# A change to a kernel

A Trainium2 kernel in raw Bass. Each change is traced through the code before it is run; then its result is given, and at the end why.

## The inputs

From the reference program:

~~~python
D_MODEL = 1024
BATCH = 1
SEQ = 1024
DEPTH = 1
DEC_BATCH = 8
DEC_SEQ = 16
PAST_LEN = 512
CHUNK = 64
RMS_EPS = 1e-6
L2_EPS = 1e-6
A_HEADS = 8
A_HEAD_DIM = 64
A_WIDTH = A_HEADS * A_HEAD_DIM
A_PREV_CHUNKS = 8
A_REACH = A_PREV_CHUNKS * CHUNK
A_BAND = A_REACH + CHUNK
MAX_REL = 128
B_HEADS = 4
B_DK = 128
B_DV = 128
B_KW = B_HEADS * B_DK
B_VW = B_HEADS * B_DV
B_CONV_CH = 2 * B_KW + B_VW
CONV_WIDTH = 4
D_FF = 4 * D_MODEL
IN_SPLIT_SIZES = (A_WIDTH, A_WIDTH, A_WIDTH, B_CONV_CH, B_VW, B_HEADS, B_HEADS, D_MODEL, D_MODEL)
IN_COLS = sum(IN_SPLIT_SIZES)
kernel_name = "hybrid_chunkband_attn_gated_deltanet_step"
_drawn_inputs = setup_inputs
def setup_inputs(seed: int = 0) -> dict:
    key = jax.random.key(seed)
    ks = jax.random.split(key, 24)
    f32 = jnp.float32
    cache_len = min(A_REACH, PAST_LEN)
    def nrm(k, shape, scale):
        return jax.random.normal(k, shape, f32) * scale
    def gain(k, shape):
        return 1.0 + 0.02 * jax.random.normal(k, shape, f32)
    return {
        'x_prompt': nrm(ks[0], (BATCH, SEQ, D_MODEL), 1.0),
        'x_sample': nrm(ks[1], (DEC_BATCH, DEC_SEQ, D_MODEL), 1.0),
        'cache_attn_k': nrm(ks[2], (DEPTH, DEC_BATCH, cache_len, A_HEADS, A_HEAD_DIM), 1.0),
        'cache_attn_v': nrm(ks[3], (DEPTH, DEC_BATCH, cache_len, A_HEADS, A_HEAD_DIM), 1.0),
        'state_conv': nrm(ks[4], (DEPTH, DEC_BATCH, CONV_WIDTH - 1, B_CONV_CH), 1.0),
        'state_delta': nrm(ks[5], (DEPTH, DEC_BATCH, B_HEADS, B_DK, B_DV), B_DK ** -0.5),
        'norm_mix_pre': gain(ks[6], (DEPTH, D_MODEL)),
        'w_in': nrm(ks[7], (DEPTH, D_MODEL, IN_COLS), D_MODEL ** -0.5),
        'rel_bias': nrm(ks[8], (DEPTH, A_HEADS, 2 * MAX_REL + 1), 0.2),
        'conv_w': nrm(ks[9], (DEPTH, CONV_WIDTH, B_CONV_CH), CONV_WIDTH ** -0.5),
        'a_log': jnp.log(jax.random.uniform(ks[10], (DEPTH, B_HEADS), f32, 1.0, 16.0)),
        'dt_bias': nrm(ks[11], (DEPTH, B_HEADS), 0.1),
        'delta_norm_w': gain(ks[12], (DEPTH, B_DV)),
        'w_proj_a': nrm(ks[13], (DEPTH, A_WIDTH, D_MODEL), A_WIDTH ** -0.5),
        'w_proj_b': nrm(ks[14], (DEPTH, B_VW, D_MODEL), B_VW ** -0.5),
        'w_out': nrm(ks[15], (DEPTH, D_MODEL, D_MODEL), D_MODEL ** -0.5),
        'norm_mix_post': gain(ks[16], (DEPTH, D_MODEL)),
        'norm_mlp_pre': gain(ks[17], (DEPTH, D_MODEL)),
        'w_up': nrm(ks[18], (DEPTH, D_MODEL, D_FF), D_MODEL ** -0.5),
        'w_down': nrm(ks[19], (DEPTH, D_FF, D_MODEL), D_FF ** -0.5),
        'norm_mlp_post': gain(ks[20], (DEPTH, D_MODEL)),
    }
def setup_inputs(seed=0):
    import zlib
    import numpy as np
    out = dict(_drawn_inputs(seed))
    spreads = {}
    factors = {'dt_bias': 3.915,
     'delta_norm_w': 37.28,
     'norm_mix_post': 10.265,
     'norm_mlp_pre': 37.399,
     'norm_mlp_post': 64.425,
     'rel_bias': 6.114,
     'cache_attn_k': 3.377}
    for name, (base, spread) in spreads.items():
        noise = np.random.default_rng([zlib.crc32(name.encode()), seed]).standard_normal(out[name].shape)
        drawn = base * np.exp(spread * noise) if base else spread * noise
        out[name] = __import__('jax').numpy.asarray(drawn.astype(out[name].dtype))
    for name, factor in factors.items():
        out[name] = (out[name] * factor).astype(out[name].dtype)
    return out
~~~

## The kernel

This version passes the check below. Parts that the changes do not touch are left out, as marked.

~~~python
import math
from contextlib import ExitStack
import concourse.bass as bass
from concourse import mybir
ALU = mybir.AluOpType
ACT = mybir.ActivationFunctionType
AX = mybir.AxisListType
F32 = mybir.dt.float32
F32R = mybir.dt.float32r
P = 128
D = 1024
DC = D // P
TP = 1024
NB, TS = 8, 16
T = TP + NB * TS
NT = T // P
NPT = TP // P
TG, NTG = 384, T // 384
AH, AD = 8, 64
AW = AH * AD
# ... lines 21 to 25 left out
CC = CONV // P
FF = 4 * D
# ... lines 28 to 38 left out
    shape = list(a.shape)
    shape[at] = n
# ... lines 41 to 43 left out
def sems(env, tag, *names):
    made = [env.nc.alloc_semaphore(name=f"{tag}_{n}") for n in names]
    env.sems += made
    return made
# ... lines 48 to 50 left out
    env.sems = []
def weight_pipe(env, tag, memory):
    w = Env()
    w.raw, w.hi, w.lo = memory
# ... lines 55 to 82 left out
def stage_norm_in(env):
# ... lines 84 to 90 left out
    with ExitStack() as c:
# ... lines 92 to 114 left out
        def split(act, g):
            act.wait_ge(gained, g + 1)
            act.activation(out_of(env.x_hi, g), h[:, g % HRING, :, :], ACT.Copy).then_inc(hi_made, 1)
# ... lines 118 to 131 left out
        def _(sp):
# ... lines 133 to 155 left out
        def _(act):
# ... lines 157 to 174 left out
        def _(dve):
# ... lines 176 to 198 left out
        def _(pool):
# ... lines 200 to 221 left out
        def _(pe):
# ... lines 223 to 258 left out
def stage_in_proj(env):
    nc, I = env.nc, env.inp
    with ExitStack() as c:
# ... lines 262 to 272 left out
        env.proj_sent = ([(sem, 16 * count(len(ORDER), "out")) for sem in sent]
                         + [(sem, 16 * count(len(ORDER), "conv", "z")) for sem in y_sent])
        prod = w.prod
        wab, ab_land = env.wab, env.ab_land
        at = env.arena
# ... lines 278 to 303 left out
        sprod, sev, usum, uhi_made, ulo_made, x_dve, x_act = sems(
            env, "i", "seven_products", "seven_read", "w_sums", "w_sums_hi", "w_sums_lo", "x_sums_dve", "x_sums_act")
        at = (nc.sbuf_base + 31) // 32 * 32
        def low(name, shape):
            nonlocal at
            t, plain_ = (nc.alloc_sbuf_tensor_at(name + tag, shape, dt, offset=at)[:, :, :] for tag, dt in (("", F32R), ("_sum", F32)))
            at += 4 * math.prod(shape[1:])
            return t, plain_
        G0, G1, G2 = (slice(g * TG, (g + 1) * TG) for g in range(NTG))
        H0, H1 = slice(0, DC // 2), slice(DC // 2, DC)
# ... lines 314 to 321 left out
        X = {1: x_part["11"], 2: x_part["21"], 3: x_part["22"], 4: T_[4], 5: T_[1], 6: T_[2], 7: T_[3]}
# ... lines 323 to 334 left out
        at = env.arena + 2 * 4 * T
# ... lines 336 to 357 left out
        def _(sp):
# ... lines 359 to 371 left out
        def _(pool):
# ... lines 373 to 397 left out
        def _(act):
# ... lines 399 to 405 left out
            def x_sum_hi(k):
                act.wait_ge(x_dve, X_TOTAL[k])
                act.activation(T_[k][0], T_sum[k][1], ACT.Copy).then_inc(x_act, 1)
# ... lines 409 to 488 left out
        def _(dve):
# ... lines 490 to 503 left out
            for g in range(NTG):
                dve.wait_ge(ab_rows, g + 1)
                dve.tensor_copy(ab_row[:, g * TG:(g + 1) * TG], rows[g][:, 0:TG]).then_inc(ab_read, 1)
# ... lines 507 to 527 left out
            def sum_step(one, two, op, out, out_sum, n, made):
                nonlocal sums
                if n < 2:
                    dve.wait_ge(x_dve, sums) if sums else None
                    dve.tensor_tensor(out_sum[n], one[n].bitcast(F32), two[n].bitcast(F32), op).then_inc(x_dve, 1)
                elif n == 2:
                    dve.wait_ge(x_dve, sums)
                    dve.tensor_tensor(out_sum[1], out_sum[0], out_sum[1], ALU.add).then_inc(x_dve, 1)
                else:
                    dve.wait_ge(x_act, made)
                    dve.tensor_tensor(out[1], out_sum[1], out[0].bitcast(F32), ALU.subtract).then_inc(x_dve, 1)
# ... lines 539 to 557 left out
            def last_group(i, s):
                dve.wait_ge(*seven(i, 3 * s + 1))
                src = bank["ab"[s]]
                if KIND[i] != "conv":
# ... lines 562 to 565 left out
                    dve.tensor_copy(part_of(i, s, 2), src[:, 0:TG]).then_inc(sev, 1)
# ... lines 567 to 573 left out
                dve.tensor_copy(rp[s][:, hist + 2 * TG:hist + TP], src[:, 0:rest]).then_inc(conv_in, 1)
                dve.tensor_copy(rs[s][:, :, hist:], src[:, rest:TG].rearrange("p (b t) -> p b t", t=TS)
                                ).then_inc(sev, 1)
            def first_product(i):
                dve.wait_ge(*seven(i, 2))
                dve.tensor_copy(part_of(i, 0, 0), bank[1][:, 0:TG]).then_inc(sev, 1)
# ... lines 580 to 646 left out
        def _(pe):
# ... lines 648 to 663 left out
            def plain(i, at):
                for s in range(2):
                    pe.wait_ge(w.lo_made, 2 * i + s + 1 + WRING)
                    for g in range(NTG):
# ... lines 668 to 671 left out
                        else:
                            n = 0
                            for c in range(DC):
                                x_hi, x_lo = [R[x][:, c, :] if c < DC // 2 else (env.x_hi, env.x_lo)[x][:, c, tokens] for x in range(2)]
# ... lines 676 to 699 left out
            for i in range(S0, S1):
                for s, mine in ((0, ((1, H0), (2, H1))), (1, ((4, H1),))):
                    pe.wait_ge(w.lo_made, 2 * i + s + 1 + WRING)
                    bank_free(i, "ab"[s])
                    slab_products(pe, w, s, env.x_hi, env.x_lo, bank["ab"[s]][:, 0:TG], range(DC), G2).then_inc(sprod, 1)
                    for k, part in mine:
                        bank_free(i, k)
                        if k == 4 and i == S0:
                            pe.wait_ge(x_dve, X_READY[k])
                        block(w.hi[s][:, part, :], w.lo[s][:, part, :], X[k], bank[k])
                for k in (6, 7, 5, 3):
                    pe.wait_ge(ulo_made, 4 * (i - S0) + UORDER.index(k) + 1)
                    if i == S0 and k != 3:
                        pe.wait_ge(x_dve, X_READY[k])
# ... lines 714 to 716 left out
            pe.wait_ge(x_dve, len(x_order) + 4)
            for i in range(S1, HALF):
                plain(i, i - SKIP)
def stage_attention(env):
# ... lines 721 to 728 left out
    k_l0, v_l0, k_l1, v_l1 = sems(env, "a", "k_cache_landed0", "v_cache_landed0", "k_cache_landed1",
                                  "v_cache_landed1")
    k_landed, v_landed = (k_l0, k_l1), (v_l0, v_l1)
    rb_in, ext_out, hank_in, sb_in, picked = sems(env, "a", "rb_in", "ext_out", "hank_in", "sb_in", "picked")
    far_made, = sems(env, "a", "far_made")
    ext_made, pre_made, pre_a, pre_d, bias_made, saved = sems(
        env, "a", "ext_made", "pre_made", "pre_read_act", "pre_read_dve", "bias_made", "saved")
    s_made, s_edge, s_read, s_part, p_made, p_scaled = sems(
        env, "a", "s_made", "s_edge", "s_read", "s_part", "p_made", "p_scaled")
    tr_made, tr_read, tt_read, av_made, av_read, r_made, qd_made, tk_made, tk_read = sems(
        env, "a", "tr_made", "tr_read", "far_tile_read", "av_made", "av_read", "r_made", "qd_made", "tk_made", "tk_read")
    with ExitStack() as c:
# ... lines 741 to 745 left out
        tail_out = nc.alloc_sbuf_tensor_at("a_tail_out", [ROWS, CONV], F32,
                                           offset=env.ob_at + 4 * (NT - NPT // 2) * AW)
# ... lines 748 to 761 left out
        late = env.c_at + 4 * CC * 256
# ... lines 763 to 824 left out
        def _(sp):
# ... lines 826 to 867 left out
        def _(pool):
# ... lines 869 to 932 left out
        def _(act):
            for n in range(0, NPRE, 2):
                pre_read(act, n, lambda d, x: act.activation(d, x, ACT.Copy), pre_a)
            def turned(u):
# ... lines 937 to 942 left out
                if blocks(u) > 4:
                    act.activation(turned_p(u)[:, n:KEYS], TT[:, P * (u % 2):P * (u % 2) + P], ACT.Copy).then_inc(tt_read, 1)
                act.activation(turned_p(u)[:, 0:n], TR[u % 2][:, 0:n], ACT.Copy).then_inc(tr_read, 1)
            def key(j):
# ... lines 947 to 950 left out
                act.activation(kt[b % 2][:, pair, :], TK[:, :], ACT.Copy).then_inc(tk_read, 1)
            for st in range(STEPS):
                if 0 <= st - 3 < NU:
                    turned(st - 3)
                if st < NU:
# ... lines 956 to 960 left out
                    act.activation(x, x, ACT.Exp, scale=-1.0, bias=nmax[:, st % SR:st % SR + 1],
                                   accum_out=rsum[:, st % SR:st % SR + 1]).then_inc(p_made, 1)
# ... lines 963 to 965 left out
        def _(dve):
# ... lines 967 to 980 left out
            def soft(u):
# ... lines 982 to 985 left out
                if u >= SR:
                    dve.wait_ge(tr_made, u - SR + 1)
                    dve.wait_ge(p_made, u - SR + 1)
# ... lines 989 to 1008 left out
            def recip(u):
                dve.wait_ge(p_made, u + 1)
# ... lines 1011 to 1015 left out
            def out(u):
# ... lines 1017 to 1023 left out
                else:
                    if b:
                        dve.wait_ge(tk_made, side["X", b - 1] + 1)
                    dve.tensor_copy(so[:, :], O[:, 0:P]).then_inc(av_read, 1)
            def stood(b):
                dve.wait_ge(tk_made, side["X", b] + 1)
# ... lines 1030 to 1056 left out
        def _(pe):
# ... lines 1058 to 1131 left out
            def turn_stream(b):
                pe.wait_ge(av_read, group(stream(b)) + 1)
                pe.wait_ge(tk_read, side["X", b])
# ... lines 1135 to 1175 left out
def stage_delta(env):
    nc, I, O_ = env.nc, env.inp, env.out
    L = 64
# ... lines 1179 to 1193 left out
        at = 0 if len(ns) == 4 or g + 1 == NG else 2
# ... lines 1195 to 1236 left out
        kind, n, s = item
# ... lines 1238 to 1251 left out
        for kind in ("grp", "prep", "scan", "heads", "fin"):
# ... lines 1253 to 1256 left out
    for eng, what in (("pe", "products"), ("act", "moved"), ("dve", "combined"), ("pool", "masked")):
        for kind in ("grp", "prep", "scan", "heads", "fin"):
            sem[eng, kind], = sems(env, "d", f"{kind}_{what}")
# ... lines 1260 to 1270 left out
    c_in = sems(env, "d", "c_landed0", "c_landed1")
    z_in, sq_made, gates, gsum, gexp, cleared, dstep, osq, own, sent, mem4_made = sems(
        env, "d", "z_landed", "sq_made", "gates", "gate_sums", "gate_exps", "cleared", "dstep", "o_squared",
        "state_sent", "states_sent", "member4")
    st_l, = sems(env, "d", "states_landed")
    ahead0, ahead1, ahead_hi = sems(env, "d", "slab0_landed", "slab1_landed", "slab0_hi")
    with ExitStack() as c:
        def sb(name, shape):
            return c.enter_context(nc.sbuf_tensor("d_" + name, shape, F32))
        def at(name, shape, offset):
            return nc.alloc_sbuf_tensor_at("d_" + name, shape, F32, offset=offset)
# ... lines 1282 to 1292 left out
        X = [sb(f"x{i}", [P, 2, L]) for i in range(4)]
# ... lines 1294 to 1344 left out
        def _(sp):
# ... lines 1346 to 1384 left out
        def _(pool):
# ... lines 1386 to 1467 left out
        def _(act):
# ... lines 1469 to 1475 left out
            for item in SCHED:
# ... lines 1477 to 1549 left out
                else:
# ... lines 1551 to 1555 left out
                    if n == 1:
                        act.wait_ge(ahead0, 32)
                        act.activation(env.hi0[:, :, :], env.raw[0][:, :, :], ACT.Copy).then_inc(ahead_hi, 1)
                did("act", ins, item)
        @block.vector
        def _(dve):
# ... lines 1562 to 1575 left out
            dve.tensor_reduce(mem4[:, :], m8, AX.X, ALU.add).then_inc(mem4_made, 1)
            for item in SCHED:
# ... lines 1578 to 1683 left out
                else:
# ... lines 1685 to 1696 left out
                    else:
                        i = int(s[4])
                        wait(dve, "pe", *item)
                        dve.wait_ge(z_in, 16 * sum(len(GROUPS[i]) // 2 for i in range(n + 1)))
# ... lines 1701 to 1708 left out
        def _(pe):
# ... lines 1710 to 1876 left out
def stage_tail(env):
    nc, I, O_ = env.nc, env.inp, env.out
    NH = FF // (2 * P)
    NP_, ND = 2 * NH, 2 * NT
    NT0 = TG // P
    PORDER, UORDER = (1, 2, 4, 6, 3, 7, 5), (7, 5, 6, 3)
# ... lines 1883 to 1892 stand in the diff
    landing = {}
    total = [0, 0]
    for n, key in enumerate(SLABS):
        if n >= 2:
            total[n % 2] += 32 if key[0] == "m" else 16
        landing[n] = total[n % 2]
    hiddens = [(q, a, 0) for q in range(NH) for a in range(2)]
    hiddens += [(q, a, g) for q in range(NH, NP_) for a, g in ((0, 1), (1, 2), (1, 1), (0, 2))]
    hidden_no = {key: e for e, key in enumerate(hiddens)}
    READ = {(0, 1): 3, (1, 2): 6, (1, 1): 7, (0, 2): 8}
    def downs(q):
        return range(2 * NT0) if q < NH else range(2 * NT0, ND)
# ... lines 1905 to 1907 left out
    def downs_until(q):
        return down_no(q, downs(q)[0])
    land = sems(env, "t", "slab_landed0", "slab_landed1")
    hi_made, lo_made = sems(env, "t", "slab_hi", "slab_lo")
    act_hi, act_lo = sems(env, "t", "act_hi", "act_lo")
    g_in = sems(env, "t", *[f"gates_landed{i}" for i in range(G4)])
    sig, m_prod, m_free, m_scaled, m_sum, mh_made, ml_made = sems(
        env, "t", "sigmoids", "merge_products", "merge_free", "merge_scaled", "merge_sum", "merged_hi", "merged_lo")
    gain_in, gmlp_in, gout_in = sems(env, "t", "gain_landed", "gain_mlp_landed", "gain_out_landed")
    x_in = sems(env, "t", *[f"x_landed{i}" for i in range(XS)])
    r_out = sems(env, "t", *[f"resid_sent{i}" for i in range(XS)])
    o_prod, y0_made, sq0, base, sq1, root1, inv1, y_made, r_made, sq2, root2, inv2, h_made, turned, h_hi, h_lo = sems(
        env, "t", "o_products", "y0_made", "y0_squared", "y0_mean", "y1_squared", "root1", "inv1", "y_made",
# ... lines 1921 to 1928 stand in the diff
    with ExitStack() as c:
        where = env.tail_at
        def at(name, shape, dt=F32, offset=None):
            nonlocal where
            o = where if offset is None else offset
            if offset is None:
                where += (4 * math.prod(shape[1:]) + 31) // 32 * 32
            return nc.alloc_sbuf_tensor_at("t_" + name, shape, dt, offset=o)
        both = env.both
        xlo = at("act_lo", [P, DC, T], F32R, offset=env.arena)
        y0 = at("y0", [P, NT, 512], offset=env.arena)
        xt = [at(f"x{i}", [P, D], offset=env.arena + 4 * (NT * 512 + i * D)) for i in range(XS)]
        acc = at("acc", [P, NT, D], offset=env.arena)
        HI = where
# ... lines 1943 to 1946 left out
        FW = T - TG
        f_hi, f_lo = ([[at(f"f_{kind}{par}{a}", [P, FW], F32R, offset=HI + 4 * FW * (4 * par + 2 * k + a))
                        for a in range(2)] for par in range(2)] for k, kind in enumerate(("hi", "lo")))
        t2, t2_sum = ([at(f"t2_{kind}{tag}", [P, DC // 2, TG], dt, offset=HI + 32 * FW + 2 * DC * TG * k)[:, :, :]
                       for k, kind in enumerate(("hi", "lo"))] for tag, dt in (("", F32R), ("_sum", F32)))
        MH = where
        mh = at("merged_hi", [P, DC, T], F32R)
        mh_sum = at("merged_hi_sum", [P, DC, T], offset=MH)
        rin = at("resid_in", [P, NT, D], offset=MH)
        ML = where
        ml = at("merged_lo", [P, DC, T], F32R)
        ml_sum = at("merged_lo_sum", [P, DC, T], offset=ML)
# ... lines 1959 to 1973 left out
        f = [at(f"f{i}", [P, TG]) for i in range(2)]
        stat = at("stat", [P, 6, NT])
        U, U_sum = {}, {}
        for i, k in enumerate(UORDER):
            o = GT + i * SLAB if i < 3 else where_hi1
            U[k] = [at(f"u{k}_{kind}", [P, DC // 2, P], F32R, offset=o + n * SLAB // 2)[:, :, :] for n, kind in enumerate(("hi", "lo"))]
            U_sum[k] = at(f"u{k}_sum", [P, DC // 2, P], offset=o + SLAB // 2)[:, :, :]
        more = [at(f"f{2 + i}", [P, TG], offset=where_hi1 + SLAB + 4 * TG * i) for i in range(2)]
        up_sum = {(0, 1): f[0], (1, 1): f[1], (0, 2): more[0], (1, 2): more[1]}
        H0, H1 = slice(0, DC // 2), slice(DC // 2, DC)
        G0, G1, G2 = (slice(g * TG, (g + 1) * TG) for g in range(NTG))
# ... lines 1985 to 1997 stand in the diff
        raw = env.raw
        hi0, lo0 = env.hi0, env.lo0
        B = [c.enter_context(nc.psum_tensor(f"t_B{i}", [P, 512], F32)) for i in range(8)]
        block = c.enter_context(nc.Block())
# ... lines 2002 to 2014 left out
                return wm[0][key[2]], wm[1][key[2]]
            return (wm[0][2], wm[1][2]) if key[2] == 0 else (hi0, lo0)
        MSTEP = [(m, g) for m in range(DC) for g in range(NTG)]
        NM = len(MSTEP)
# ... lines 2019 to 2025 stand in the diff
            return slice(t * P, (t + 1) * P)
        def up_half(key, x):
            return x[:, H1, :] if key[0] == "u" and key[1] >= NH and key[2] else x[:, :, :]
        def product(q, k):
            return p_made, N7 * (q - NH) + PORDER.index(k) + 1
        def part_read(q, e):
            return p_read, NE * (q - NH) + e
        def hidden_part(x, key):
            q, a, g = key
            return x[q % 2][a][:, 0:TG] if q < NH else x[q % 2][a][:, (g - 1) * TG:g * TG]
        @block.sync
        def _(sp):
# ... lines 2038 to 2040 left out
            def load(n):
                key = SLABS[n]
                if n >= 3:
                    sp.wait_ge(lo_made, n - 2)
                if key[0] == "d" and key[1] + 1 >= NH:
                    sp.wait_ge(usum, 4 * (min(key[1] + 1, NP_ - 1) - NH + 1))
                dst, sem = raw[n % 2], land[n % 2]
                if key[0] == "m":
                    for k, name in enumerate(("w_proj_a", "w_proj_b")):
                        sp.dma_start(dst[:, 4 * k:4 * k + 4, :], I[name].rearrange("l (c p) n -> p (l c) n", p=P)[
                            :, :, tile(key[1])]).then_inc(sem, 16)
                elif key[0] == "w":
                    half, i = divmod(key[1], 4)
                    sp.dma_start(flat(dst).rearrange("p (c n) -> p c n", n=512),
                                 w_out[:, 2 * i:2 * i + 2, half * 512:half * 512 + 512]).then_inc(sem, 16)
                elif key[0] == "u":
                    sp.dma_start(dst[:, :, :], w_up[:, :, tile(2 * (key[1] % NH) + key[2])]).then_inc(sem, 16)
                else:
                    sp.dma_start(flat(dst), w_down[2 * (key[1] % NH) + key[2]]).then_inc(sem, 16)
# ... lines 2060 to 2086 left out
            for n in (14, 15):
                load(n)
            sp.dma_start(gain1[:, :], I["norm_mix_post"].to_broadcast([P, D])).then_inc(gain_in, 16)
            sp.dma_start(gain2[:, :], I["norm_mlp_pre"].to_broadcast([P, D])).then_inc(gmlp_in, 16)
            for t in range(XS):
                load_x(t)
            for n in (16, 17):
                load(n)
            for t in range(NT):
                sp.wait_ge(r_made, t + 1)
# ... lines 2097 to 2105 stand in the diff
            sp.wait_ge(p_made, N7 * (NP_ - NH))
            sp.dma_start(gain3[:, :], I["norm_mlp_post"].to_broadcast([P, D])).then_inc(gout_in, 16)
            for i in range(NTG):
                sp.dma_start(rin[:, 3 * i:3 * i + 3, :], env.resid[3 * i:3 * i + 3].rearrange("t p d -> p t d")
# ... lines 2110 to 2121 left out
        def _(pool):
            def split(n):
                key = SLABS[n]
                h, lo = made_in(key)
                pool.wait_ge(hi_made, n)
                pool.tensor_tensor(up_half(key, lo), up_half(key, raw[n % 2]), up_half(key, h).bitcast(F32), ALU.subtract
                                   ).then_inc(lo_made, 1)
# ... lines 2129 to 2133 left out
            for i in range(NM):
                if i == 0:
                    split(1)
                if i in SPLIT_AT:
                    split(SPLIT_AT[i])
# ... lines 2139 to 2143 left out
            for n in (12, 13, 14, 15):
                split(n)
            residual(0)
            split(16)
            residual(1)
# ... lines 2149 to 2154 stand in the diff
                pool.wait_ge(f_hi_made, e + 1)
                pool.tensor_tensor(hidden_part(f_lo, key), x[:, :], hidden_part(f_hi, key).bitcast(F32), ALU.subtract
                                   ).then_inc(f_lo_made, 1)
            wa, wb = raw
            USUM = {7: (wa[:, H0, :], wb[:, H0, :], ALU.subtract), 5: (wb[:, H0, :], wb[:, H1, :], ALU.add),
                    6: (U_sum[5], wa[:, H0, :], ALU.subtract), 3: (wa[:, H1, :], U_sum[6], ALU.subtract)}
            def w_sums(q):
                for e, k in enumerate(UORDER):
                    if q > NH:
                        pool.wait_ge(*product(q - 1, k))
                    if k in (6, 3):
                        pool.wait_ge(usum, 4 * (q - NH) + e)
                    one, two, op = USUM[k]
                    pool.tensor_tensor(U_sum[k], one, two, op).then_inc(usum, 1)
            def w_sums_lo(q):
                for e, k in enumerate(UORDER):
                    pool.wait_ge(uhi_made, 4 * (q - NH) + e + 1)
                    pool.tensor_tensor(U[k][1], U_sum[k], U[k][0].bitcast(F32), ALU.subtract).then_inc(ulo_made, 1)
            for a in range(2):
                hidden((0, a, 0))
                split(slab["u", 1, a])
            for a in range(2):
# ... lines 2177 to 2183 stand in the diff
                            hidden((q + 1, a, 0))
                        split(slab["u", q + 2, a])
                    if q + 2 == NH:
                        w_sums(q + 2)
                        w_sums_lo(q + 2)
                    continue
                for a in range(2):
                    split(slab["u" if q + 2 < NP_ else "d", min(q + 2, NP_ - 1), a])
                hidden((q + 1, 0, 1))
                if q + 2 < NP_:
                    w_sums(q + 2)
# ... lines 2195 to 2203 left out
        def _(act):
            def split(n):
                key = SLABS[n]
                act.wait_ge(land[n % 2], landing[n]) if n > 1 else None
                if key[0] == "m" and key[1] >= 2:
                    act.wait_ge(m_prod, 3 * (key[1] - 1))
                elif key == ("w", 3):
                    act.wait_ge(m_prod, 3 * 7)
                elif key[0] == "w" and key[1] >= 4:
                    act.wait_ge(m_prod, NM)
                elif key[0] == "u" and key[1] <= NH:
                    act.wait_ge(*((up_made, 2 * key[1] - 1 + key[2]) if key[1] else (o_prod, NT)))
                elif key[0] == "u":
# ... lines 2217 to 2224 stand in the diff
                if n == 0:
                    for cc in range(4):
                        act.activation(xhi[:, cc, group(0)], both[:, cc, group(0)], ACT.Copy).then_inc(act_hi, 1)
                    return
                act.activation(xhi[:, 4 * k:4 * k + 4, group(g)], both[:, 4 * k:4 * k + 4, group(g)], ACT.Copy
# ... lines 2230 to 2233 left out
            def merged_high(i):
                m, g = MSTEP[i]
                act.wait_ge(m_sum, i + 1)
                act.activation(mh[:, m, group(g)], gate[i % G4][:, 0, :], ACT.Copy).then_inc(mh_made, 1)
# ... lines 2238 to 2271 left out
            def first(t):
                act.wait_ge(o_prod, NT + t + 1)
# ... lines 2274 to 2281 left out
            def second(t):
# ... lines 2283 to 2286 left out
                root(ss2[:, t:t + 1], rs2[:, t:t + 1], 1.0 / D, env.eps[:, 0:1], root2)
            def h_high(t):
                act.wait_ge(turned, t + 1)
                for half in range(2):
                    act.activation(mh[:, 4 * half:4 * half + 4, tile(t)],
                                   B[1 + 2 * (t % 2) + half][:, :].rearrange("p (c m) -> p c m", m=P), ACT.Copy
                                   ).then_inc(h_hi, 1)
            for t in range(NT):
                first(t)
                if t >= 1:
# ... lines 2297 to 2302 stand in the diff
                if key[0] < NH:
                    src, x = B[5 + e % 3][:, 0:TG], f[e % 2]
                    act.wait_ge(up_made, e + 1)
                    if e >= 2:
# ... lines 2307 to 2315 left out
                act.activation(hidden_part(f_hi, key), x[:, :], ACT.Copy).then_inc(f_hi_made, 1)
            def x_sum_hi(k):
                act.wait_ge(x_dve, T_STEPS.index((k, "sum")) + 1)
                act.activation(X[k][0], X_sum[k][1], ACT.Copy).then_inc(x_act, 1)
            def w_sums_hi(q):
                for e, k in enumerate(UORDER):
                    act.wait_ge(usum, 4 * (q - NH) + e + 1)
                    act.activation(U[k][0], U_sum[k], ACT.Copy).then_inc(uhi_made, 1)
            hidden((0, 0, 0))
            split(slab["u", 1, 0])
            h_high(NT - 2)
            hidden((0, 1, 0))
            split(slab["u", 1, 1])
            hidden((1, 0, 0))
            h_high(NT - 1)
# ... lines 2331 to 2350 stand in the diff
                for a, g in ((0, 1), (1, 2), (1, 1), (0, 2)):
                    hidden((q + 1, a, g))
                if q + 2 < NP_:
                    w_sums_hi(q + 2)
            for t in range(NT - 1):
                act.wait_ge(added, down_no(NP_ - 2, 2 * t + 1) + 1 if t >= NT0 else downs_until(NH))
# ... lines 2357 to 2373 left out
        def _(dve):
# ... lines 2375 to 2387 left out
            for i, (m, g) in enumerate(MSTEP):
# ... lines 2389 to 2391 left out
                for k in range(2):
                    dve.tensor_tensor(x[:, k, :], x[:, k, :], B[2 * g + k][:, 0:TG], ALU.mult).then_inc(m_free, 1)
                dve.wait_ge(m_free, 2 * i + 2)
                dve.tensor_tensor(x[:, 0, :], x[:, 0, :], x[:, 1, :], ALU.add).then_inc(m_sum, 1)
            for t in range(NT):
                dve.wait_ge(o_prod, t + 1)
                dve.tensor_copy(y0[:, t, :], bank_o[t % 3][:, :]).then_inc(y0_made, 1)
            dve.wait_ge(sq0, NT)
            dve.tensor_scalar(ssb, ss0, 1.0 / D, EPS, ALU.mult, ALU.add).then_inc(base, 1)
# ... lines 2401 to 2422 left out
            def h_low(t):
                for half in range(2):
                    dve.wait_ge(h_hi, 2 * t + half + 1)
                    cs = slice(4 * half, 4 * half + 4)
                    dve.tensor_tensor(ml[:, cs, tile(t)], B[1 + 2 * (t % 2) + half][:, :].rearrange("p (c m) -> p c m", m=P),
                                      mh[:, cs, tile(t)].bitcast(F32), ALU.subtract).then_inc(h_lo, 1)
# ... lines 2429 to 2448 left out
            def x_step(k, *what):
                nonlocal steps
                hi, lo = X_sum[k]
                if steps:
                    dve.wait_ge(x_dve, steps)
                if what == ("sum",):
                    ins = dve.tensor_tensor(lo, hi, lo, ALU.add)
                elif what == ("lo",):
                    dve.wait_ge(x_act, (6, 4, 7, 5).index(k) + 1)
                    ins = dve.tensor_tensor(X[k][1], lo, X[k][0].bitcast(F32), ALU.subtract)
                else:
                    term, n = what
                    one, two, op = TSUM[k][term]
                    first_ = X_sum[k][n] if one is None else one[n].bitcast(F32)
                    ins = dve.tensor_tensor(X_sum[k][n], first_, two[n].bitcast(F32), op)
                ins.then_inc(x_dve, 1)
                steps += 1
            def parts(q):
# ... lines 2467 to 2471 left out
                dve.tensor_copy(c11, m(1)).then_inc(p_read, 1)
                dve.wait_ge(*product(q, 6))
                dve.wait_ge(*part_read(q, 1))
                dve.tensor_tensor(c12, c11, m(6), ALU.add).then_inc(p_read, 1)
                dve.wait_ge(*part_read(q, 2))
                dve.tensor_tensor(c11, c11, m(2), ALU.add).then_inc(p_read, 1)
                dve.wait_ge(*product(q, 7))
                dve.tensor_tensor(c21, c12, m(7), ALU.add).then_inc(p_read, 1)
                dve.wait_ge(*part_read(q, 4))
                dve.tensor_tensor(c12, c12, m(3), ALU.add).then_inc(p_read, 1)
                dve.wait_ge(*product(q, 5))
                dve.tensor_tensor(c22, c21, m(5), ALU.add).then_inc(p_read, 1)
# ... lines 2484 to 2490 stand in the diff
                        dve.wait_ge(r_out[i], 16 * len(range(i, NT, XS)))
                    dve.wait_ge(h_made, NT)
                    dve.wait_ge(sq2, NT)
                if q + 1 >= NH:
                    parts(q + 1)
                if q:
                    dve.wait_ge(added, downs_until(q))
                if q == 2:
                    dve.wait_ge(h_hi, 2 * NT)
# ... lines 2500 to 2507 stand in the diff
                    a = acc[:, t, 512 * half:512 * half + 512]
                    dve.wait_ge(down_made, e + 1)
                    if q in (0, NH):
# ... lines 2511 to 2518 stand in the diff
                    if q == NP_ - 2 and t == NT - 1:
                        last_gained(half)
                        if half == 0:
# ... lines 2522 to 2532 stand in the diff
            dve.wait_ge(gained3, 2)
            dve.wait_ge(r_in[2], 16)
            for half in range(2):
                cols = slice(512 * half, 512 * half + 512)
# ... lines 2537 to 2539 left out
        def _(pe):
            for i, (m, g) in enumerate(MSTEP):
                if g == 0 and m:
                    pe.wait_ge(lo_made, slab["m", m])
                if m:
                    pe.wait_ge(m_free, 2 * (i - NTG) + 2)
                h, lo = made_in(("m", m))
# ... lines 2547 to 2569 left out
            for o in range(2 * NT):
# ... lines 2571 to 2573 left out
                if o == 0:
                    pe.wait_ge(lo_made, slab["w", 3])
                if o == 2:
                    pe.wait_ge(m_free, 2 * NM)
                if o == NT:
                    pe.wait_ge(lo_made, slab["w", 7])
# ... lines 2580 to 2584 left out
                for cc in range(DC):
                    h, lo = (flat(x) for x in made_in(("w", 4 * half + cc // 2)))
# ... lines 2587 to 2590 left out
                last.then_inc(o_prod, 1)
                if half and t >= 2:
                    turn(t - 2)
            def up(q, a):
                e = 2 * q + a
                pe.wait_ge(lo_made, slab["u", q, a])
                if q == a == 0:
                    pe.wait_ge(h_lo, 2 * NT0)
# ... lines 2599 to 2608 left out
                last.then_inc(up_made, 1)
            def up_parts(q):
                if q == NH:
                    pe.wait_ge(up_read, 2 * NH)
                else:
                    pe.wait_ge(*part_read(q - 1, NE))
                for k in PORDER:
                    if k in (1, 4):
                        pe.wait_ge(lo_made, slab["u", q, 0 if k == 1 else 1])
                    if k in UORDER:
# ... lines 2619 to 2624 stand in the diff
                        w_hi, w_lo = U[k]
                    else:
# ... lines 2627 to 2633 stand in the diff
                    last.then_inc(p_made, 1)
            def row_pair(q, d, first, last):
                t, half = divmod(d, 2)
                cols = slice(512 * half, 512 * half + 512)
                mine = tile(t if q < NH else t - NT0)
                n = 0
                for a in range(2):
                    h, lo = (flat(x) for x in made_in(("d", q, a)))
                    for p_, q_ in ((f_lo[q % 2][a], h), (f_hi[q % 2][a], lo), (f_hi[q % 2][a], h)):
                        done = pe.matmul(B[down_no(q, d) % 4][:, :], p_[:, mine], q_[:, cols],
# ... lines 2644 to 2651 left out
            def down(q):
                pe.wait_ge(lo_made, slab["d", q, 1])
                pe.wait_ge(f_lo_made, made(q))
                for d in downs(q):
# ... lines 2656 to 2659 left out
                    row_pair(q, d, True, True).then_inc(down_made, 1)
            def down_last():
                q = NP_ - 2
                ds = downs(q)
                pe.wait_ge(lo_made, slab["d", q, 1])
# ... lines 2665 to 2668 left out
                pe.wait_ge(lo_made, slab["d", q + 1, 1])
                pe.wait_ge(f_lo_made, made(q + 1))
                for i, d in enumerate(ds):
# ... lines 2672 to 2674 left out
                    row_pair(q + 1, d, False, True).then_inc(down_made, 1)
# ... lines 2676 to 2690 left out
def build(nc, inp, out):
    with ExitStack() as ctx:
        env = Env()
        env.nc, env.inp, env.out, env.sems = nc, inp, out, []
        def sb(name, shape, dt=F32, c=ctx):
            return c.enter_context(nc.sbuf_tensor(name, shape, dt))
        env.ident = sb("ident", [P, P])
        env.eps = sb("eps", [P, 1])
        env.gains = sb("gains", [P, 1, DC])
        env.proj = nc.dram_tensor("proj", [sum(NSLAB) * P, T], F32).ap()
        env.resid = nc.dram_tensor("resid", [NT, P, D], F32).ap()
        env.arena = (nc.sbuf_base + 31) // 32 * 32
        env.both = sb("oa_ob", [P, DC, T])
        env.oa, env.ob = env.both[:, 0:4, :], env.both[:, 4:8, :]
        env.ob_at = env.arena + DC * T // 2 * 4
        env.tail_at = env.arena + DC * T * 4
        top = nc.sbuf_usable_end // 32 * 32 - 4 * SLAB
        env.raw = [nc.alloc_sbuf_tensor_at(f"t_raw{i}", [P, DC, P], F32, offset=top + i * SLAB) for i in range(2)]
        env.hi0, env.lo0 = (nc.alloc_sbuf_tensor_at(f"t_{kind}0", [P, DC, P], F32R, offset=top + (2 + i) * SLAB)
                            for i, kind in enumerate(("hi", "lo")))
        env.top = top
        with ExitStack() as mix:
# ... lines 2713 to 2730 left out
            env.qk_in, env.v_in, env.c_in = sems(env, "a", "qk_in", "v_in", "c_in")
            with ExitStack() as qkv:
                with ExitStack() as xc:
                    env.x_at = (nc.sbuf_base + 31) // 32 * 32
                    env.x_hi, env.x_lo = sb("x_hi", [P, DC, T], F32R, xc), sb("x_lo", [P, DC, T], F32R, xc)
                    env.wab = sb("w_ab", [P, DC, 32], c=xc)
                    env.w_in_pipe = weight_pipe(env, "i", slab_memory(env, "i", xc))
                    env.ab_land, = sems(env, "i", "ab_land")
# ... lines 2739 to 2767 left out
    for name, shape in _OUTS.items():
# ... lines 2769 to 2772 left out
~~~

## The check

Each version is built for the chip and then run in the instruction-level simulator with its race detector on. The run must end, and the outputs must be finite and agree with the reference within bounds. A version can fail by a data race, a semaphore race, a deadlock, NaN or inf, wrong values, a read of memory that it has not written, or a refusal by the build. The simulator fills memory that was never written with NaN and refuses most reads of bytes that still belong to an earlier tile. The race detector takes semaphore waits and drains, with what follows from them, as order. Queue order serves between TensorE's matmuls and transposes, except in the row-tile case below; on another engine it does not order a compute instruction's write after an earlier compute instruction's read, whatever the distance. It also counts as data races, when nothing orders them, two engines on one PSUM bank and 32-partition quadrant, reads included; two matmuls from different row tiles of one tiling mode into one bank and quadrant; and two Pool instructions in which different Q7 cores both read or both write the same 16 partitions, the cores being counted from each operand's start partition. A wait on an engine's compute instruction covers its earlier compute instructions. Most reads of SBUF or PSUM bytes last written under another tensor's name are refused, padding included.

## Change 1, to the kernel above

~~~diff
--- before.py
+++ after.py
@@ -1883,10 +1883,10 @@
     N7, NE = len(PORDER), 8
     G4, XS, TS3 = 4, 4, 3
     SLABS = ([("m", 0), ("m", 1), ("w", 0), ("m", 2), ("w", 1), ("m", 3), ("w", 2), ("m", 4), ("m", 5), ("m", 6),
-              ("m", 7), ("w", 3), ("w", 4), ("w", 5), ("w", 6), ("w", 7), ("u", 0, 0), ("u", 0, 1), ("u", 1, 0),
-              ("u", 1, 1)])
+              ("m", 7), ("w", 3), ("w", 4), ("w", 5), ("w", 6), ("w", 7), ("u", 0, 0), ("u", 0, 1), ("d", 0, 0),
+              ("d", 0, 1), ("u", 1, 0), ("u", 1, 1)])
     for j in range(NP_):
-        SLABS += [("d", j, 0), ("d", j, 1)]
+        SLABS += [("d", j, 0), ("d", j, 1)] if j else []
         if j + 2 < NP_:
             SLABS += [("u", j + 2, 0), ("u", j + 2, 1)]
     slab = {key: n for n, key in enumerate(SLABS)}
@@ -1921,8 +1921,8 @@
         "resid_made", "resid_squared", "root2", "inv2", "h_made", "h_turned", "h_hi", "h_lo")
     up_made, up_read, f_sq, f_hi_made, f_lo_made, down_made, added = sems(
         env, "t", "up_made", "up_read", "f_squared", "f_hi", "f_lo", "down_made", "added")
-    p_made, p_read, usum, uhi_made, ulo_made, x_dve, x_act = sems(
-        env, "t", "seven_products", "seven_read", "w_sums", "w_sums_hi", "w_sums_lo", "x_sums_dve", "x_sums_act")
+    p_made, p_read, usum, uhi_made, ulo_made, x_dve, x_act, x_moved = sems(
+        env, "t", "seven_products", "seven_read", "w_sums", "w_sums_hi", "w_sums_lo", "x_sums_dve", "x_sums_act", "x_sums_moved")
     r_in = sems(env, "t", *[f"resid_landed{i}" for i in range(NTG)])
     sq3, root3, inv3, y3_made, out_pool, out_dve, sent, base3, gained3 = sems(
         env, "t", "acc_squared", "root3", "inv3", "y3_made", "out_pool", "out_dve", "sent", "last_mean", "last_gained")
@@ -1985,13 +1985,20 @@
         def views(hi, lo, h, g):
             return [x[:, h, g] for x in (hi, lo)]
         x11, x12, x21, x22 = (views(mh, ml, h, g) for h, g in ((H0, G1), (H0, G2), (H1, G1), (H1, G2)))
-        X = {1: x11, 2: x21, 3: x22, 4: x12, 6: t2, 7: views(mh, ml, H0, G0), 5: views(mh, ml, H1, G0)}
-        X_sum = {4: views(mh_sum, ml_sum, H0, G2), 6: t2_sum, 7: views(mh_sum, ml_sum, H0, G0), 5: views(mh_sum, ml_sum, H1, G0)}
+        room = env.arena + 4 * NT0 * D
+        first7, first5 = ([[at(f"t{k}_{kind}{tag}", [P, DC // 2, TG], dt, offset=room + (2 * i + n) * 2 * DC * TG)[:, :, :]
+                            for n, kind in enumerate(("hi", "lo"))] for tag, dt in (("", F32R), ("_sum", F32))]
+                          for i, k in enumerate((7, 5)))
+        X = {1: x11, 2: x21, 3: x22, 4: x12, 6: t2, 7: first7[0], 5: first5[0]}
+        X_sum = {4: views(mh_sum, ml_sum, H0, G2), 6: t2_sum, 7: first7[1], 5: first5[1]}
+        X_kept = {7: views(mh, ml, H0, G0), 5: views(mh, ml, H1, G0)}
         TSUM = {6: ((x22, x12, ALU.subtract), (None, x11, ALU.add)), 4: ((t2, x21, ALU.subtract),),
                 7: ((t2, x11, ALU.subtract),), 5: ((x22, t2, ALU.subtract),)}
-        EARLY = [(6, 0, 0), (6, 0, 1), (6, 1, 0), (6, 1, 1), (6, "sum"), (6, "lo"), (4, 0, 0), (4, 0, 1), (4, "sum"), (4, "lo")]
-        LATE = [(7, 0, 0), (7, 0, 1), (7, "sum"), (5, 0, 0), (5, 0, 1), (7, "lo"), (5, "sum"), (5, "lo")]
-        T_STEPS = EARLY + LATE
+        T_STEPS_AT = {2: ((6, 0, 0), (6, 0, 1)), 3: ((6, 1, 0), (6, 1, 1)), 4: ((6, "sum"),), 6: ((6, "lo"), (4, 0, 0)),
+                      7: ((4, 0, 1), (7, 0, 0)), 8: ((4, "sum"), (7, 0, 1)), 9: ((7, "sum"), (5, 0, 0)),
+                      10: ((4, "lo"), (5, 0, 1)), 11: ((7, "lo"), (5, "sum")), 13: ((5, "lo"),)}
+        T_STEPS = [todo for q in T_STEPS_AT for todo in T_STEPS_AT[q]]
+        T_HI_AT = {q + 1: todo[0] for q in T_STEPS_AT for todo in T_STEPS_AT[q] if todo[1] == "sum"}
         T_READY = {k: T_STEPS.index((k, "lo")) + 1 for k in X_sum}
         assert where <= env.top, (where, env.top)
         ss0, ssb, ss1, rs1, ss2, rs2 = (stat[:, i, :] for i in range(6))
@@ -2019,7 +2026,6 @@
         SPLIT_AT = {1: 2, 3: 3, 4: 4, 6: 5, 7: 6, 9: 7, 12: 8, 15: 9, 18: 10, 21: 11}
         bank_o = (B[6], B[7], B[0])
         bank_p = {1: 5, 2: 6, 4: 7, 6: 5, 3: 4, 7: 6, 5: 5}
-        T_AT = {6: 2 + EARLY.index((6, "sum")), 4: 2 + EARLY.index((4, "sum"))}
         def group(g):
             return slice(g * TG, (g + 1) * TG)
         def tile(t):
@@ -2097,9 +2103,11 @@
                 sp.dma_start(env.resid[t], xt[t % XS][:, :]).then_inc(r_out[t % XS], 16)
                 if t >= 1 and t - 1 + XS < NT:
                     load_x(t - 1 + XS)
-                if t in (5, 6):
-                    load(t + 13)
-            for n in range(20, len(SLABS)):
+                if t in (2, 3):
+                    load(t + 16)
+                if t in (6, 7):
+                    load(t + 14)
+            for n in range(22, len(SLABS)):
                 load(n)
             for i in range(XS):
                 sp.wait_ge(r_out[i], 16 * len(range(i, NT, XS)))
@@ -2149,6 +2157,8 @@
             split(17)
             for t in range(2, NT):
                 residual(t)
+                if t in (5, 6):
+                    split(t + 13)
             def hidden(key):
                 e = hidden_no[key]
                 x = f[e % 2] if key[0] < NH else up_sum[key[1:]]
@@ -2177,7 +2187,8 @@
                 hidden((1, a, 0))
             for q in range(NP_ - 1):
                 for a in range(2):
-                    split(slab["d", q, a])
+                    if q:
+                        split(slab["d", q, a])
                 if q + 1 < NH:
                     for a in range(2):
                         if q:
@@ -2217,8 +2228,8 @@
                     act.wait_ge(*product(key[1] - 1, (2, 4)[key[2]]))
                 elif key[0] == "d" and key[1] == NP_ - 1:
                     act.wait_ge(*product(key[1], (2, 4)[key[2]]))
-                elif key[0] == "d" and key[1]:
-                    act.wait_ge(down_made, downs_until(key[1]))
+                elif key[0] == "d":
+                    act.wait_ge(*((down_made, downs_until(key[1])) if key[1] else (o_prod, NT)))
                 act.activation(up_half(key, made_in(key)[0]), up_half(key, raw[n % 2]), ACT.Copy).then_inc(hi_made, 1)
             def piece(n):
                 g, k = divmod(n, 2)
@@ -2297,6 +2308,8 @@
                     second(t - 1)
                 if t >= 2:
                     h_high(t - 2)
+                if t in (6, 7):
+                    split(t + 12)
             second(NT - 1)
             def hidden(key):
                 e = hidden_no[key]
@@ -2331,20 +2344,22 @@
             hidden((1, 1, 0))
             for q in range(NP_ - 1):
                 for a in range(2):
-                    split(slab["d", q, a])
+                    if q:
+                        split(slab["d", q, a])
                 if q + 1 < NH:
                     for a in range(2):
                         if q:
                             hidden((q + 1, a, 0))
                         split(slab["u", q + 2, a])
-                    if q == T_AT[6] + 1:
-                        x_sum_hi(6)
-                    if q == T_AT[4] + 1:
-                        x_sum_hi(4)
+                    if q in T_HI_AT:
+                        x_sum_hi(T_HI_AT[q])
                     if q + 2 == NH:
                         w_sums_hi(q + 2)
-                        x_sum_hi(7)
-                        x_sum_hi(5)
+                        act.wait_ge(up_made, 2 * NH)
+                        act.wait_ge(x_dve, len(T_STEPS))
+                        for k in (7, 5):
+                            for kept, made_ in zip(X_kept[k], X[k]):
+                                act.activation(kept, made_.bitcast(F32), ACT.Copy).then_inc(x_moved, 1)
                     continue
                 for a in range(2):
                     split(slab["u" if q + 2 < NP_ else "d", min(q + 2, NP_ - 1), a])
@@ -2484,7 +2499,6 @@
                 dve.wait_ge(*part_read(q, 6))
                 dve.tensor_tensor(c21, c21, m(4), ALU.subtract).then_inc(p_read, 1)
                 dve.tensor_tensor(c12, c12, m(5), ALU.add).then_inc(p_read, 1)
-            early, late = list(EARLY), list(LATE)
             for q in range(NP_ - 1):
                 if q == 0:
                     for i in range(XS):
@@ -2500,8 +2514,8 @@
                     dve.wait_ge(h_lo, 2 * NT)
                     dve.wait_ge(y_made, 2 * NT)
                     dve.wait_ge(o_prod, 2 * NT)
-                if q == NH - 2:
-                    dve.wait_ge(up_made, 2 * NH)
+                if q == NH:
+                    dve.wait_ge(x_moved, 4)
                 for d in downs(q):
                     t, half = divmod(d, 2)
                     e = down_no(q, d)
@@ -2511,8 +2525,6 @@
                         dve.tensor_copy(a, B[e % 4][:, :]).then_inc(added, 1)
                     else:
                         dve.tensor_tensor(a, a, B[e % 4][:, :], ALU.add).then_inc(added, 1)
-                    if q == NH - 2 and late:
-                        x_step(*late.pop(0))
                     if q == NP_ - 2 and half == 0:
                         for done in {3: (0, 1), 4: (2, 3)}.get(t, (t - 1,)):
                             finish(done)
@@ -2522,11 +2534,8 @@
                             dve.wait_ge(sq3, NT)
                             dve.tensor_scalar(ssb[:, t:t + 1], ss0[:, t:t + 1], 1.0 / D, EPS, ALU.mult, ALU.add
                                               ).then_inc(base3, 1)
-                if 2 <= q < NH - 2 and early:
-                    x_step(*early.pop(0))
-                if q == NH - 2:
-                    while late:
-                        x_step(*late.pop(0))
+                for todo in T_STEPS_AT.get(q, ()):
+                    x_step(*todo)
             dve.wait_ge(root3, NT)
             dve.reciprocal(rs1[:, NT - 1:NT], rs1[:, NT - 1:NT]).then_inc(inv3, 1)
             dve.wait_ge(inv3, NT)
@@ -2619,6 +2628,9 @@
                         pe.wait_ge(ulo_made, 4 * (q - NH) + UORDER.index(k) + 1)
                     if k in T_READY and q == NH:
                         pe.wait_ge(x_dve, T_READY[k])
+                    if k == 7 and q > NH:
+                        pe.wait_ge(x_moved, 4)
+                    x_hi, x_lo = X_kept[k] if k in X_kept and q > NH else X[k]
                     if k in (6, 7, 5):
                         pe.wait_ge(*part_read(q, {6: 1, 7: 3, 5: 2}[k]))
                     if k in UORDER:
@@ -2627,7 +2639,7 @@
                         w_hi, w_lo = (wm[x][k == 4][:, H0 if k == 1 else H1, :] for x in range(2))
                     n = 0
                     for cc in range(DC // 2):
-                        for p_, q_ in ((w_lo, X[k][0]), (w_hi, X[k][1]), (w_hi, X[k][0])):
+                        for p_, q_ in ((w_lo, x_hi), (w_hi, x_lo), (w_hi, x_hi)):
                             last = pe.matmul(B[bank_p[k]][:, 0:TG], p_[:, cc, :], q_[:, cc, :],
                                              start=n == 0, stop=n == 3 * DC // 2 - 1)
                             n += 1
~~~

### Trace

1. Hunks in order.
 - SLABS: `("d",0,0)`, `("d",0,1)` move ahead of `("u",1,*)`.
 - New semaphore `x_moved`.
 - X[7], X[5] and their sums move to new tiles at `room`. `X_kept` names the mh/ml G0 views. `T_STEPS_AT` and `T_HI_AT` replace EARLY/LATE and `T_AT`.
 - SP issues loads 18 and 19 at t = 2, 3, loads 20 and 21 at t = 6, 7, and the rest from 22.
 - Pool splits 18, 19 after residual(5), residual(6). ACT splits them at t = 6, 7, with an `o_prod` wait for d,0. Both skip d in the q = 0 trip.
 - ACT copies X[7], X[5] into `X_kept` at q = 14.
 - DVE drops its `up_made` wait, waits `x_moved` at q = 16, and runs steps per q.
 - PE picks X or `X_kept`, with an `x_moved` wait.

2. Slab numbering. u,0 is 16, 17; d,0 is 18, 19; u,1 is 20, 21. The loop then adds u,2 as 22, 23 and d,1 as 24, 25. ACT issues 18, 19 in the t loop, 20, 21 around `hidden((0,a,0))`, then 22, 23 at q = 0 and 24, 25 at q = 1. Pool has the same order, so `pool.wait_ge(hi_made, n)` names the right slab. SP issues 18, 19, 20, 21, then 22 on. The parity of each key is unchanged, and `landing` is rebuilt from the same list. PE waits by `slab[...]`, which follows.

3. Does SP stall on `sp.wait_ge(lo_made, n - 2)`? Load 18 at t = 2 needs 16 and comes after r_made 3. Pool runs split(16) and split(17) before residual(2), so both are done, and load 19 (needs 17) passes at t = 3. Load 20 at t = 6 needs 18, and Pool split(18) precedes residual(6), hence r_made 7. Load 21 at t = 7 needs 19, ahead of residual(7). No stall arises. Raw slots are reused only after lo_made, which follows hi_made, so both readers are finished.

4. Can Pool's new wait close a cycle? Pool stands at split(18) after residual(5), wanting ACT's split at t = 6. ACT there has passed first(6) (o_prod 16), second(5) (residual 5) and h_high(4) (turned 5). PE's turn(4) follows the products of t = 6 and needs h of tile 4, which depends on residual 4. Nothing printed needs residual(6). Split(19) wants ACT t = 7: second(6) uses residual(6), already done, and h_high(5) needs turn(5) at PE's t = 7. Slab 19 was loaded at SP's t = 3. Load_x(7), load_x(8) are issued at SP's t = 4, 5, before load 20. DVE's loop there is left out; a tile-by-tile order with h one or two tiles behind y fits.

5. Where do the early d,0 halves land? The printed return gives `(wm[0][2], wm[1][2])` and `(hi0, lo0)`. The w branch of `made_in` is left out. The printed waits help: ("w", 3) waits `m_prod, 3 * 7`, when m6 has left its slot, and m0 lives in hi0; so w3 fits hi0/lo0, and w0 to w2 fit wm. Slabs w4 and up wait for `NM`, which fits the former x_hi space. The first four are read until o_prod NT, exactly the new wait for d,0. Pool's lo write follows hi_made, hence the same wait. Whether a gain or h tile shares wm[2] cannot be read from the printed lines, and nothing printed puts one there.

6. Space of the new tiles. room = arena + 12288. Each tile is 4*384*4 = 6144 bytes, four make 24576, ending at arena + 36864. That is exactly acc rows 3 to 8 (acc is 9*4096). No growth. Names t7_hi, t7_lo, t5_hi, t5_lo with and without `_sum` are distinct.

7. Earlier users of those bytes include xlo, y0 tiles 6 to 8, xt. DVE's first write there is step (7,0,0) at q = 7. By then it has waited r_out, h_made and sq2 at q = 0, and h_hi, h_lo, y_made and o_prod 2*NT at q = 2. PE's merge reads of xlo precede o_prod on its queue. For q < 16, `downs` covers d = 0..5, acc rows 0 to 2, bytes below room. Ordered.

8. Step counts. Per q: 2:2, 3:2, 4:1, 6:2, 7:2, 8:2, 9:2, 10:2, 11:2, 13:1, in all 18. `T_HI_AT` is {5:6, 9:4, 10:7, 12:5}, so the x_act order is 6, 4, 7, 5, matching `(6, 4, 7, 5).index(k) + 1`. (6,"lo") at q = 6 waits x_act 1 from ACT q = 5; (4,"lo") at 10 waits 2 from 9; (7,"lo") at 11 waits 3 from 10; (5,"lo") at 13 waits 4 from 12. ACT at q = 5 wants x_dve 5, made after DVE's q = 4 downs, which need only finished PE work. ACT always trails what it waits on by one trip and leads what waits on it. No cycle.

9. Data order of the sums. t2 is complete at (6,"lo"), before (4,0,0), (7,0,0) and (5,0,0). X_sum[4] overwrites x12 only at q = 6, after (6,0,0) and (6,0,1) read it. 7 reads t2 and x11, 5 reads x22 and t2; none is overwritten. Is t2's lo half free at q = 2, a trip earlier than before? t2's bytes begin at HI + 32*FW, past the f tiles, and old PE reads there are covered by o_prod at q = 2. Each sum tile is written in full under `_sum`, then rewritten under its F32R name before PE reads that name.

10. The copy at ACT q = 14. `hidden((15,1,0))` already waits up_made 32, so `up_made, 2 * NH` adds no stall, and x_dve 18 needs DVE's q = 13 only; split(d,14) already waited for PE's down(13). PE's reads of mh/ml G0 by `up` end at up_made 32. DVE's h_low accesses of those views precede its x_dve increments. The copies write mh and ml under their own names in F32R from finished F32R values, so values hold. ACT reading and writing SBUF is legal. Four increments match `x_moved, 4`.

11. PE. At q = 16 X[7], X[5] are read after T_READY. These include ACT's hi half, since "lo" waited x_act. At q > 16 k = 7 waits x_moved 4, and k = 5 follows 7 in PORDER, so it is covered.

12. Does DVE's acc copy at q = 16 overwrite tiles PE still reads? `parts(q + 1)` at q = 15 ran parts(16), which waits product(16, 7) and product(16, 5), the last readers. ACT's reads are covered by `dve.wait_ge(x_moved, 4)`, placed before the downs. That wait also orders DVE's own older writes, through ACT's x_dve 18. Rows 3 to 8 are copied, not added, at q = 16, so no stale value enters. Later rin over mh follows all p_made, behind PE's x_moved waits.

13. Does removing DVE's `up_made, 2 * NH` expose something? It guarded the in-place sums in mh/ml G0, which DVE no longer writes; the guard now sits on ACT.

14. Weighing. No fault follows from printed lines. The riskiest access is acc rows 3 to 8 over the new tiles, closed by the product waits in parts(16) with `dve.wait_ge(x_moved, 4)`. Next is the early d,0 storage, closed by the o_prod NT wait if the left-out slot map is as step 5 infers. The forecast is a pass.

Verdict before the run: it passes the check (chance of passing: 87 in 100).

### Result

The version passed the check. It also gave the right result on a Trainium2 chip.

## Why change 1 passed

A near version was refused by the build:

~~~text
ValueError: only gpsimd can initiate dmas that cast (dtypes that differ, or float32r to float32r), but attempted to cast in_=AP(tensor=SBTensorHandle(name='t_t7_hi_13005', shape=VecI64([128, 4, 384]), dtype=dt.float32r, base_partition=0, manual_sbuf_range=(29376, 35520), manual_base_name='t_t7_hi', donated_from=None), offset=0, ap=[[1536, 128], [384, 4], [1, 384]], const_val=None, runtime_checks=(), dep_tracking_offset=None) to out=AP(tensor=SBTensorHandle(name='t_merged_hi_12959', shape=VecI64([128, 8, 1152]), dtype=dt.float32r, base_partition=0, manual_sbuf_range=(90816, 127680), manual_base_name='t_merged_hi', donated_from=None), offset=0, ap=[[9216, 128], [1152, 4], [1, 384]], const_val= [cut]
~~~

From that version to this one:

~~~diff
--- before.py
+++ after.py
@@ -2109,10 +2109,4 @@
                     load(t + 14)
             for n in range(22, len(SLABS)):
-                if SLABS[n] == ("d", NH - 1, 0):
-                    sp.wait_ge(up_made, 2 * NH)
-                    sp.wait_ge(x_dve, len(T_STEPS))
-                    for k in (7, 5):
-                        for kept, made_ in zip(X_kept[k], X[k]):
-                            sp.dma_start(kept, made_).then_inc(x_moved, 16)
                 load(n)
             for i in range(XS):
@@ -2362,4 +2356,9 @@
                     if q + 2 == NH:
                         w_sums_hi(q + 2)
+                        act.wait_ge(up_made, 2 * NH)
+                        act.wait_ge(x_dve, len(T_STEPS))
+                        for k in (7, 5):
+                            for kept, made_ in zip(X_kept[k], X[k]):
+                                act.activation(kept, made_.bitcast(F32), ACT.Copy).then_inc(x_moved, 1)
                     continue
                 for a in range(2):
@@ -2517,5 +2516,5 @@
                     dve.wait_ge(o_prod, 2 * NT)
                 if q == NH:
-                    dve.wait_ge(x_moved, 64)
+                    dve.wait_ge(x_moved, 4)
                 for d in downs(q):
                     t, half = divmod(d, 2)
@@ -2631,5 +2630,5 @@
                         pe.wait_ge(x_dve, T_READY[k])
                     if k == 7 and q > NH:
-                        pe.wait_ge(x_moved, 64)
+                        pe.wait_ge(x_moved, 4)
                     x_hi, x_lo = X_kept[k] if k in X_kept and q > NH else X[k]
                     if k in (6, 7, 5):
~~~

The easiest place to break is the move of X[7] and X[5] back into the mh/ml G0 views, since both source and destination tiles are F32R. The near version moved them with `sp.dma_start(kept, made_).then_inc(x_moved, 16)`. Its message refuses that pair, `t_t7_hi` to `t_merged_hi`: only gpsimd may start a DMA that casts, and float32r to float32r counts as a cast. The DMA skill page agrees: a float32r source is read as float32, so a float32r destination always casts, and a cast needs GpSimd.

This version uses `act.activation(kept, made_.bitcast(F32), ACT.Copy)`, a compute write from a float32 view, so the rule does not apply.

Order is kept by the code. `act.wait_ge(up_made, 2 * NH)` ends PE's reads of G0. `act.wait_ge(x_dve, len(T_STEPS))` requires all 18 steps. Four copies raise `x_moved` to 4. DVE waits for 4 before its q = 16 downs copy over acc rows 3 to 8, where the temporary tiles lie; PE waits for 4 at k = 7 for q > 16, and k = 5 follows. PE's last reads of the temporaries are closed by the products 7 and 5 waits in parts(16), run at q = 15.

The trace in hindsight. The forecast was right. Step 10 decided it: ACT may do this copy, into F32R, after both waits; step 12 closed the reuse of acc rows 3 to 8. Step 10 did not set the DMA cast rule beside it.

Step 9 is loose in "X_sum[4] overwrites x12 only at q = 6", which holds as "not before q = 6": the writes start there with (4,0,0), then come (4,0,1) at q = 7, (4,"sum") and ACT's hi copy at 8 and 9, and (4,"lo") at 10. The conclusion stands, since (6,0,0) and (6,0,1) read x12 at q = 2.

Steps 4 and 5 leaned on left-out lines: DVE's tile loop and the w branch of `made_in`. The pass settles for this program that no deadlock or refused overlap arises there.

To carry over. When a change moves float32r data between SBUF tiles, check which engine moves it: a DMA from sync into a float32r destination counts as a cast and is refused, while a ScalarE copy from a float32 view builds. Then check that the copy waits for the last reader of its destination and that the reuse of its source waits for the copy.
